# A change to a kernel

A Trainium2 kernel in raw Bass. Each change is traced through the code before it is run; then its result is given, and at the end why.

## The inputs

From the reference program:

~~~python
D_MODEL = 1024
BATCH = 1
SEQ = 256
DEPTH = 1
GDN_HEADS = 8
GDN_DK = 128
GDN_DV = 128
GDN_CONV = 4
GDN_CHUNK = 64
DIL_PATTERN = ((128, 1), (512, 4), (2048, 16))
DIL_HEADS_PER_GROUP = 4
DIL_HD = 128
DIL_BLOCK = 128
N_EXPERTS = 64
TOP_K = 8
N_GROUPS = 8
TOPK_GROUPS = 4
D_EXPERT = 256
D_SHARED = 256
ROUTE_SCALE = 2.5
MOE_TOKEN_BLOCK = 512
EPS = 1e-6
GDN_QK_W = GDN_HEADS * GDN_DK
GDN_V_W = GDN_HEADS * GDN_DV
N_DIL_GROUPS = len(DIL_PATTERN)
DIL_HEADS = N_DIL_GROUPS * DIL_HEADS_PER_GROUP
DIL_W = DIL_HEADS * DIL_HD
DIL_OUT_W = DIL_HEADS_PER_GROUP * DIL_HD
SPLIT_WIDTHS = (GDN_QK_W, GDN_QK_W, GDN_V_W, GDN_V_W, GDN_HEADS, GDN_HEADS,
                DIL_W, DIL_W, DIL_W, D_MODEL, D_MODEL)
IN_W = sum(SPLIT_WIDTHS)
SPLIT_OFFSETS = tuple(sum(SPLIT_WIDTHS[:i + 1]) for i in range(len(SPLIT_WIDTHS) - 1))
DEPTH_2 = 2
N_MIXERS = 2
N_META = 16
N_HEADS = 8
HEAD_DIM = D_MODEL // (2 * N_HEADS)
V_DIM = 2 * HEAD_DIM
CONV_WIDTH = 3
CONV_GROUPS = 8
def setup_inputs(seed=0):
    out = dict(first_inputs(seed))
    for name, value in second_inputs(seed + 1).items():
        if name != "x":
            out[name + "_2"] = value
    return out
def setup_inputs(seed=0):
    import zlib
    import numpy as np
    out = dict(_drawn_inputs(seed))
    spreads = {}
    factors = {'dil_q_norm_g': 3.562, 'dil_k_norm_g': 3.084}
    for name, (base, spread) in spreads.items():
        noise = np.random.default_rng([zlib.crc32(name.encode()), seed]).standard_normal(out[name].shape)
        drawn = base * np.exp(spread * noise) if base else spread * noise
        out[name] = __import__('jax').numpy.asarray(drawn.astype(out[name].dtype))
    for name, factor in factors.items():
        out[name] = (out[name] * factor).astype(out[name].dtype)
    return out
~~~

## The kernel

This version passes the check below. Parts that the changes do not touch are left out, as marked.

~~~python
from contextlib import ExitStack
import concourse.bass as bass
import numpy as np
from concourse import mybir
ALU = mybir.AluOpType
ACT = mybir.ActivationFunctionType
AX = mybir.AxisListType
F32 = mybir.dt.float32
F32R = mybir.dt.float32r
P = 128
D = 1024
KB = 8
T = 256
META = 16
L = T + META
# ... lines 16 to 26 left out
NDENSE = 16
NMID = 16
NRARE = NE - NDENSE - NMID
CAP = 64
NIT = NRARE // 2
LAST = NIT - 1
# ... lines 33 to 38 stand in the diff
LEVELS = [1, 2, 4, 8, 16, 32, 64]
CONST = {"cn": [("ident", 128), ("ones", 128), ("tri", 128), ("eps", 1)],
         "cg": [("pm1", 128), ("pm2", 128), ("lo1", 128)] + [(f"up{s}", 128) for s in LEVELS],
# ... lines 42 to 45 left out
def columns(table):
    at, out = 0, {}
    for name, n in table:
        out[name] = (at, n)
        at += n
    return out, at
def constants():
# ... lines 53 to 55 left out
    def low(a, b, s):
        return (a // (2 * s) == b // (2 * s)) & (a // s % 2 == 1) & (b // s % 2 == 0)
# ... lines 58 to 80 left out
def slot_key(n):
    p, j = SLOTS[n]
    return ("w_in", j if p is None else 4 * j + p)
def mid(q):
    return NDENSE + q
def rare(q):
    return NDENSE + NMID + 2 * q
def stream_plan():
# ... lines 89 to 95 left out
    out += [(n, NE) for n in ("w_eg", "w_eu", "w_ed")]
    out += [("w_eg", 0), ("w_eu", 0), ("s_eg", rare(0)), ("s_eg", rare(0) + 1), ("w_ed", 0), ("s_eu", rare(0)), ("s_eu", rare(0) + 1)]
    out += [("w_eg", mid(0)), ("w_eu", mid(0)), ("w_eg", 1), ("w_ed", mid(0)), ("w_eu", 1)]
    for q in range(NIT):
# ... lines 100 to 109 stand in the diff
    for p in range(1, 4):
        out += [("w_in2", p), ("w_in2", 4 + p), ("w_in2", 8 + p)]
# ... lines 112 to 126 left out
def moving(key):
    return (key[0] == "w_in" and 28 <= key[1] < 34) or (key[0] == "w_in2" and 8 <= key[1] < 12) or \
        (key[0] in ("w_eg", "w_eu") and NDENSE <= key[1] < NDENSE + NMID)
# ... lines 130 to 139 left out
def square_counts():
    at, out = {"A": 0, "D": 0, "P": 0}, {}
# ... lines 142 to 149 left out
def low_counts():
    at, out = {"D": 0, "P": 0}, {}
# ... lines 152 to 163 left out
def bank_uses():
    at, out = {"evA": 0, "evD": 0}, {}
# ... lines 166 to 174 left out
def weave(mains, side, num, den, head=0):
    n = 0
    mains = list(mains)
    while mains:
        for g in list(mains):
            if next(g, mains) is mains:
# ... lines 181 to 191 left out
            next(side, None)
def drain(g):
# ... lines 194 to 199 stand in the diff
        "dec_act": ["bat", "ea", "e1", "ln", "kdf", "egc"],
        "dec_dve": ["gg0", "beta", "g", "gc", "kd0", "nbeg"],
        "sil_act": [("sil", p, j) for p, j in SLOTS if p is not None and j < 3],
        "tap_act": [("tap", p, j) for p, j in SLOTS if p is not None and j < 3],
# ... lines 204 to 213 left out
        "moe_pe": [("dn", i, m) for i in range(NDENSE + 1) for m in range(2)] + [("tr", k) for k in range(KB)],
        "moe_act": [x for i in range(NDENSE + 1) for x in (("si", i), ("ah", i))],
# ... lines 216 to 236 stand in the diff
    for d in range(2):
        lists[f"delta{d}_pe"] = [(x, r) for r in range(2) for x in
# ... lines 239 to 241 left out
        lists[f"delta{d}_act"] = [(x, r) for r in range(2) for x in
                                  ["eA", "eD", "eX", "AT"] + [("PB", s) for s in LV]
                                  + [(n, m) for n in ("u0", "S1", "u1", "sq", "std", "yh") for m in range(2)]]
# ... lines 245 to 248 left out
        lists[f"delta{d}_pool"] = [(x, r) for r in range(2) for x in
                                   ["A0", "M0", ("UO", 2), ("qd", 0), ("qd", 1)] + [("UO", s) for s in LV[1:]]
                                   + [("yl", 0), ("yl", 1)]]
        lists[f"da{d}_pe"] = [(x, r) for r in range(2) for i in range(2) for x in
                              [("sc", i)] + [("tr", i, j) for j in range(i + 1)] + [("pv", i)]]
        lists[f"da{d}_act"] = [(x, r) for r in range(2) for i in range(2) for x in
                               [("ex", i)] + [("pt", i, j) for j in range(i + 1)] + [("yh", i)]]
        lists[f"da{d}_dve"] = [(x, r) for r in range(2) for i in range(2) for x in
                               [("ms", i, j) for j in range(i + 1)] + [("nm", i), ("pw", i), ("yl", i)]]
# ... lines 258 to 270 left out
    lists.update(att_pe=pe, att_act=act, att_dve=dve, att_pool=pool)
# ... lines 272 to 281 left out
def second_uses():
    at, out = {"act": 0, "dve": 0}, {}
# ... lines 284 to 290 left out
        self.e, self.S, self.own, self.n, self.seen, self.made = e, S, own, 0, {}, {}
    def wait_ge(self, name, value):
        if name in EVT:
            value = EVT[name][value]
        if self.seen.get(name, 0) < value:
            self.e.wait_ge(self.S[name], value)
            self.seen[name] = value
    def then_inc(self, ins, name, event=None):
        self.made[name] = self.made.get(name, 0) + 1
        if event is not None:
            want = EVT[name][event] if name in EVT else event
            assert want == self.made[name], (name, event, want, self.made[name])
        ins.then_inc(self.S[name], 1)
# ... lines 304 to 309 left out
def program(nc, ins, out):
# ... lines 311 to 313 left out
    with ctx:
        def sb(name, cols, dt=F32, scope=ctx):
            return scope.enter_context(nc.sbuf_tensor(name, [P, cols], dt))[:, :]
        def sbr(name, cols, scope=ctx):
            return sb(name + "_h", cols, F32R, scope), sb(name + "_l", cols, F32R, scope)
        S = {}
# ... lines 320 to 322 left out
        sems("act", "dve", "pool", "sm", "x", "cn", "wba", "cg", "cd", "wr", "ck", "lamd", "c2", "out", "rows0", "rows_mid", "rows_pair", "rows_back")
# ... lines 324 to 329 left out
        ps = [ctx.enter_context(nc.psum_tensor(f"ps{i}", [P, 512], F32))[:, :] for i in range(8)]
# ... lines 331 to 336 left out
        sums = [sb(f"sums{i}", KB * L, scope=sy)[:, 0:2 * D].rearrange("p (t c) -> p t c", t=2) for i in range(2)]
# ... lines 338 to 357 left out
        def cn(name, rows=P, n=None):
# ... lines 359 to 416 left out
        ACC = [sb(f"acc{i}", 1024, scope=sx) for i in range(2)]
        SEL = sb("sel", 512, F32R, sx).rearrange("p (t n) -> p t n", t=2)
        ST = [sb(f"selt{i}", 256, F32R, sx) for i in range(2)]
        HM = tuple(a.rearrange("p (k n) -> p k n", k=KB) for a in sbr("hm", 1024, sx))
# ... lines 421 to 426 left out
        YP = sbr("yp", 1024, sx)
        YPS = [(YP, YP)] * LAST + [(YP, tuple(a.rearrange("p k n -> p (k n)") for a in HM))]
# ... lines 429 to 472 left out
        def ck(n, rows=P):
            o, w = CK[n]
            return ck_t[0:rows, o:o + w]
        def f32(ap):
            return ap.bitcast(F32)
# ... lines 478 to 498 left out
        def row_bank(q, j, m):
            return ps[(0 if q == LAST and j else 1) + 2 * m]
# ... lines 501 to 518 left out
        def sync_engine(e):
# ... lines 520 to 523 left out
            def load_paired(key):
                n = PAIRED[key]
                w.wait_ge("rt_pe", "cs")
                if n >= SRAW:
                    q, j = divmod((n - SRAW) // 2, 3)
                    w.wait_ge("two_pe", ("y", q, 1) if j == 2 else ("gu", q, j))
# ... lines 530 to 547 left out
            for m in range(len(PLAN)):
# ... lines 549 to 553 left out
                if m == AT["w_in", 22]:
                    for d in range(2):
                        w.wait_ge(f"delta{d}_pool", (("yl", 1), 1))
# ... lines 557 to 564 left out
                if m == AT["w_in2", 1]:
                    w.wait_ge("used", USED[HALF["w_ed", mid(LAST)] + 1])
# ... lines 567 to 572 left out
        def tensor_engine(e):
            w = Eng(e, S, "act")
            def mm(o, a, b, start=True, stop=True, skip=False):
                return e.matmul(o, a, b, start=start, stop=stop, skip_group_check=skip)
# ... lines 577 to 877 left out
            def dil_attention(s):
# ... lines 879 to 881 left out
                for i in range(2):
                    nk = P * (i + 1)
                    if i:
                        w.wait_ge(act, (("pt", 0, 0), r))
                        w.wait_ge(dve, (("yl", 0), r))
# ... lines 887 to 897 left out
                    w.then_inc(t, pe, (("sc", i), r))
                    yield
                    w.wait_ge(dve, (("pw", i), r))
                    if i == 0 and r:
                        w.wait_ge(dve, (("yl", 1), r - 1))
# ... lines 903 to 920 left out
            def up_gdn():
                for u in range(4):
# ... lines 923 to 925 left out
                    for m in range(2):
                        w.wait_ge("wl", h + m + 1)
                        for k in range(KB):
                            w.wait_ge(f"delta{(k // 2) % 2}_pool", (("yl", k % 2), k // 4))
# ... lines 930 to 936 left out
            def up_dil():
                for d in range(2):
                    w.wait_ge(f"da{d}_dve", (("yl", 1), 1))
# ... lines 940 to 1003 left out
            def rank_tokens():
                w.wait_ge("rt_dve", "mk")
                n = NE - NDENSE
# ... lines 1007 to 1009 left out
            def moe():
                def down(i, m, t):
                    h = HALF["w_ed", DENSE[i]]
                    c = [slice(f * T + t * P, f * T + (t + 1) * P) for f in range(2)]
                    w.wait_ge("wl", h + m + 1)
                    w.wait_ge("moe_pool", ("al", i))
                    if i == 0:
# ... lines 1017 to 1022 stand in the diff
                        w.then_inc(x, "used", USED[h + m])
                    else:
                        w.then_inc(x, "moe_pe", ("dn", i, m))
                def gate(i, f, k0=0, k1=8):
                    g = HALF["w_eg", DENSE[i]]
                    if i:
                        w.wait_ge("moe_act", ("si", i - 1))
                    if i >= 3:
                        w.wait_ge("two_act", ("gp", i - 2, 2))
                        w.wait_ge("two_dve", ("gl", i - 2, 2))
# ... lines 1033 to 1035 left out
                def up(i, f):
                    u = HALF["w_eu", DENSE[i]]
                    if i:
                        w.wait_ge("moe_dve", ("t2", i - 1))
                    if i >= 3:
                        w.wait_ge("two_act", ("gp", i - 2, 3))
                        w.wait_ge("two_dve", ("gl", i - 2, 3))
                    w.then_inc(proj(u + f, ps[2][:, f * T:(f + 1) * T], HI["ffn"], 0, 8), "used", USED[u + f])
                def gather(q, n):
                    w.wait_ge("two_dve", ("s", q))
                    if n >= 2:
                        w.wait_ge("two_act", ("gp", q, n - 2))
                        w.wait_ge("two_dve", ("gl", q, n - 2))
                    elif q and n:
                        w.wait_ge("moe_dve", ("t2", q + 1))
                    elif q:
                        w.wait_ge("moe_act", ("si", q + 1))
                    bk = gather_bank(q, n)
                    for k in (2 * n, 2 * n + 1):
                        for i in range(2):
                            for a in HT:
# ... lines 1057 to 1069 stand in the diff
                    for j, p in enumerate((mid(q), rare(q))):
                        for i in range(2):
                            t = mm(ps[1][:, 6 * j:6 * j + 6].rearrange("p (a e) -> p a e", a=3), SEL[:, i, j * P:(j + 1) * P], CW[:, i, :, p:p + 2], i == 0, i == 1)
                    w.then_inc(t, "two_pe", ("st", q))
                def gates_ups_mid(q):
                    w.wait_ge("two_act", ("w", q))
                    w.wait_ge("two_act", ("gh", q, 3))
                    w.wait_ge("two_dve", ("gl", q, 3))
                    for n, name in enumerate(("w_eg", "w_eu")):
                        h = HALF[name, mid(q)]
# ... lines 1080 to 1083 left out
                def gates_ups(q, n):
                    bk = ps[0 if q == LAST else 1]
                    if q == LAST:
# ... lines 1087 to 1093 stand in the diff
                        sem, v, x = paired(name, rare(q) + j)
                        w.wait_ge(sem, v)
# ... lines 1096 to 1099 left out
                    w.then_inc(t, "two_pe", ("gu", q, n))
                def turn(q, j):
# ... lines 1102 to 1113 stand in the diff
                    for f in range(2):
                        t = tr(bk[:, f * P:(f + 1) * P], AP[:, f * P:(f + 1) * P])
                    w.then_inc(t, "two_pe", ("at", q, j))
                def down_mid(q, m):
                    h = HALF["w_ed", mid(q)] + m
                    w.wait_ge("two_dve", ("al", q))
# ... lines 1120 to 1123 left out
                def down_two(q, m):
                    w.wait_ge("two_act", ("at", q, 1))
                    xs = []
                    for j in range(2):
                        sem, v, x = paired("s_ed", rare(q) + j)
                        w.wait_ge(sem, v)
                        xs.append(x)
                    for f in range(2):
                        for j in range(2):
# ... lines 1133 to 1138 stand in the diff
                        if j is None:
                            if k < 6:
                                w.wait_ge("two_dve", ("yl", LAST, 0, k // 4))
# ... lines 1142 to 1148 stand in the diff
                        for a in YPS[LAST][j]:
                            x = mm(o, a[:, k * P:(k + 1) * P], ST[j], False, j == 1 and a is YPS[LAST][j][1])
# ... lines 1151 to 1184 left out
                for q in range(LAST):
# ... lines 1186 to 1189 left out
                    turn(q, 0)
                    gate(d, 1, 4, 8)
# ... lines 1192 to 1197 stand in the diff
                    turn(q, 1)
                    gather(q + 1, 0)
                    gather(q + 1, 1)
                    down_two(q, 0)
# ... lines 1202 to 1207 stand in the diff
                            down(d, m, t)
                gates_ups_mid(LAST)
# ... lines 1210 to 1283 left out
            def scores(r, d):
# ... lines 1285 to 1295 left out
                w.then_inc(t, "att_pe", ("sc", r, d))
# ... lines 1297 to 1492 left out
        def scalar_engine(e):
# ... lines 1494 to 1548 left out
            def taps(n):
# ... lines 1550 to 1554 left out
                if p is None:
                    b = 2 * ((j - 34) % 4)
                    w.wait_ge(f"delta{(j - 34) // 4}_pool", (("yl", 1), 0))
# ... lines 1558 to 1622 left out
            def delta(p):
# ... lines 1624 to 1661 left out
                for m in range(2):
                    f = X["A"].rearrange("p (h m) j -> p h (m j)", h=2)[:, m, :]
                    w.wait_ge(dve, (("g1", m), r))
                    w.then_inc(copy(YH[0][:, 2 * p + m, :], f), me, (("yh", m), r))
                yield
            def project_set(o):
# ... lines 1668 to 1681 left out
                for n in (o, o + 2, o + 4):
# ... lines 1683 to 1685 left out
                    for d in range(2):
                        w.wait_ge(f"delta{d}_pool", (("yl", 1), 1))
# ... lines 1688 to 1693 left out
            def dil_attention(s):
# ... lines 1695 to 1698 left out
                for i in range(2):
# ... lines 1700 to 1709 left out
                    w.then_inc(copy(YB[0][:, s, i * P:(i + 1) * P], (x, y)[i][:, 0:P]), me, (("yh", i), r))
# ... lines 1711 to 1743 left out
            def moe():
                def gated(i):
                    g = HALF["w_eg", DENSE[i]]
                    if i:
                        w.wait_ge("moe_pool", ("al", i - 1))
                    w.wait_ge("used", USED[g + 1])
                    w.then_inc(act(AF, ps[0], ACT.Silu), "moe_act", ("si", i))
                def high(i):
                    w.wait_ge("moe_dve", ("t2", i))
                    if i:
                        w.wait_ge("used", USED[HALF["w_ed", DENSE[i - 1]] + 1])
                    w.then_inc(copy(AR[0], AF), "moe_act", ("ah", i))
                def gathered(q, n):
                    bk = m2(gather_bank(q, n))
                    c = slice(2 * n, 2 * n + 2)
                    w.wait_ge("two_pe", ("g", q, n))
                    if q:
                        w.wait_ge("two_pe", ("gu", q - 1, 1))
                    w.then_inc(copy(HG[:, c, :], bk[:, :, P:2 * P]), "two_act", ("gp", q, n))
                    if q:
                        w.wait_ge("used", USED[HALF["w_eu", mid(q - 1)]])
# ... lines 1765 to 1776 stand in the diff
                        t = act(wcol[a:b, min(n, 1):min(n, 1) + 1], w12[a:b, c:c + 1], ACT.Identity, bias=w12[a:b, c + 2:c + 3])
                        if n < 2:
                            w.chain(t)
                    w.then_inc(t, "two_act", ("w", q))
                def gated_two(q, j):
                    if j:
                        w.wait_ge("two_pe", ("gu", q, 1))
                        w.wait_ge("two_dve", ("a", q, 0))
                    else:
                        w.wait_ge("used", USED[HALF["w_eu", mid(q)]])
                        w.settle()
                        if q:
                            w.wait_ge("two_dve", ("a", q - 1, 1))
                    w.then_inc(act(AG, ps[0 if q == LAST and j else 1][:, 0:T], ACT.Silu), "two_act", ("si", q, j))
                def turned(q, j):
                    w.wait_ge("two_pe", ("at", q, j))
                    if j == 0:
                        if q:
                            w.wait_ge("used", USED[HALF["w_ed", mid(q - 1)] + 1])
                        w.then_inc(copy(ATM[0], m2(ps[3][:, 0:T])), "two_act", ("at", q, 0))
                        return
                    if q:
                        w.wait_ge("two_pe", ("y", q - 1, 1))
                    w.then_inc(copy(ATP, m2(ps[2 if q == LAST else 3][:, 0:T])), "two_act", ("at", q, 1))
                def rows(q, j, m):
                    c = slice(m * 512, (m + 1) * 512)
                    if j:
# ... lines 1804 to 1818 stand in the diff
                w.then_inc(copy(CT[0:64, :], ps[3][0:64, 0:T]), "rt_act", "lc")
                advance(g)
# ... lines 1821 to 2140 left out
        def vector_engine(e):
            w = Eng(e, S, "dve")
            def tt(o, a, b, op):
                return e.tensor_tensor(o, a, b, op)
# ... lines 2145 to 2148 left out
            def split(v):
# ... lines 2150 to 2154 left out
                w.then_inc(tt(WHL[1][:, c], x, f32(WHL[0][:, c]), ALU.subtract), "wl", v + 1)
# ... lines 2156 to 2170 left out
            def to_h(inst, name, c, gcol, shift=None, ks=range(KB), x=None):
# ... lines 2172 to 2174 left out
                def low(k):
                    q = 8 * inst + k
                    w.wait_ge("hh", q + 1)
                    w.then_inc(stt(H[1][:, k, c], TF[q % 3][:, 0:n], shift(k), f32(H[0][:, k, c]), ALU.add, ALU.subtract), *HLV[inst, k])
# ... lines 2179 to 2243 left out
            def decays():
# ... lines 2245 to 2261 left out
                w.then_inc(tt(kdf[:, 0, :], ps[7][:, 16:24], gc[:, 0, :], ALU.subtract), "dec_dve", "kd0")
# ... lines 2263 to 2266 left out
            def delta(p):
# ... lines 2268 to 2274 left out
                if r:
                    w.wait_ge(act, (("yh", 1), r - 1))
# ... lines 2277 to 2285 left out
                w.then_inc(tt(X["D2"], X["X"], bc4(cg("pm2")), ALU.subtract), me, ("D0", r))
# ... lines 2287 to 2304 left out
                w.then_inc(tt(X["N"], bc4(ident), X["N"], ALU.subtract), me, ("N", r))
# ... lines 2306 to 2315 left out
                for s in LV:
                    yield
                    if s < 64:
                        w.wait_ge(pe, (("p2", s), r))
                        w.then_inc(tt(X["M"], X["M"], b4(b1), ALU.subtract), me, (("M", s), r))
                    w.wait_ge(pe, (("p3", s), r))
                    w.then_inc(tt(X["N"], X["N"], b4(b0), ALU.subtract), me, (("N", s), r))
# ... lines 2323 to 2347 left out
            def project_set(o):
# ... lines 2349 to 2355 left out
                for j in range(6):
# ... lines 2357 to 2369 left out
                    for d in range(2):
                        w.wait_ge(f"delta{d}_pool", (("yl", 1), 1))
# ... lines 2372 to 2384 left out
            def dil_attention(s):
# ... lines 2386 to 2390 left out
                for i in range(2):
# ... lines 2392 to 2394 left out
                    w.wait_ge(pe, (("sc", i), r))
# ... lines 2396 to 2410 left out
                    w.wait_ge(act, (("yh", i), r))
                    w.then_inc(tt(YB[1][:, s, i * P:(i + 1) * P], (x, y)[i][:, 0:P], f32(YB[0][:, s, i * P:(i + 1) * P]), ALU.subtract),
# ... lines 2413 to 2531 left out
            def place_tokens():
# ... lines 2533 to 2541 left out
                w.then_inc(ts(mks, cms[:, :, NDENSE:NE], 0.0, ALU.is_gt), "rt_dve", "mk")
# ... lines 2543 to 2552 left out
            def moe():
                router = route()
                def total(i, m, t):
                    ex = DENSE[i]
                    a, bk = ACC[t][:, m * 512:(m + 1) * 512], ps[4 + 2 * m + t]
                    if t:
                        w.wait_ge("used", USED[HALF["w_ed", ex] + m])
                    else:
# ... lines 2561 to 2570 stand in the diff
                    w.then_inc(tt(AF, AF, ps[2], ALU.mult), "moe_dve", ("t2", i))
                def choose(q):
                    if q:
                        w.wait_ge("two_pe", ("st", q - 1))
# ... lines 2575 to 2581 left out
                    w.then_inc(t, "two_dve", ("s", q))
                def gathered(q, n):
                    c = slice(2 * n, 2 * n + 2)
                    w.wait_ge("two_act", ("gh", q, n))
                    w.then_inc(tt(HM[1][:, c, :], m2(gather_bank(q, n))[:, :, 0:P], f32(HM[0][:, c, :]), ALU.subtract), "two_dve", ("gl", q, n))
                def product_two(q, j):
                    w.wait_ge("two_act", ("si", q, j))
                    if j:
                        w.wait_ge("two_pe", ("at", q, 0))
                    elif q:
                        w.wait_ge("two_pe", ("at", q - 1, 1))
                    w.wait_ge("two_act", ("w", q))
                    w.then_inc(stt(AP, AG, wcol[:, j:j + 1], ps[0 if q == LAST and j else 1][:, T:2 * T], ALU.mult, ALU.mult), "two_dve", ("a", q, j))
# ... lines 2595 to 2606 stand in the diff
                    if q > 1:
                        w.wait_ge("rows_pair", 16 * (q - 1))
# ... lines 2609 to 2619 stand in the diff
                order_experts()
                advance(g + 1)
# ... lines 2622 to 2631 left out
                g, u, dn = (HALF[n, 0] for n in ("w_eg", "w_eu", "w_ed"))
# ... lines 2633 to 2647 left out
                for q in range(LAST):
                    d = q + 2
                    mg, mu, md = (HALF[n, mid(q)] for n in ("w_eg", "w_eu", "w_ed"))
                    dg, du, dd = (HALF[n, DENSE[d]] for n in ("w_eg", "w_eu", "w_ed"))
                    advance(mg)
                    advance(mg + 1)
                    advance(mu)
# ... lines 2655 to 2664 stand in the diff
                    advance(du + 1)
                    product_two(q, 1)
                    product(d)
# ... lines 2668 to 2675 stand in the diff
                    for t in range(2):
                        total(d, 1, t)
                mg, mu, md = (HALF[n, mid(LAST)] for n in ("w_eg", "w_eu", "w_ed"))
# ... lines 2679 to 2696 stand in the diff
                    w.then_inc(stt(R[:, j, X0], ps[BACK[j]][:, 0:T], mod[:, 40 + j:41 + j], R[:, j, X0], ALU.mult, ALU.add), "rm", j + 1)
                    if j:
# ... lines 2699 to 2765 left out
            def largest(r, d):
# ... lines 2767 to 2769 left out
                w.wait_ge("att_pe", ("sc", r, d))
# ... lines 2771 to 2783 left out
            def largest_few(r):
# ... lines 2785 to 2788 left out
                w.then_inc(tt(t4, t4, wide(SV[9][0:2, 0:4]), ALU.subtract), "att_dve", ("tm", r))
# ... lines 2790 to 2854 left out
            def attend_last():
# ... lines 2856 to 2873 left out
                for d in range(2):
                    w.wait_ge("att_act", ("oh", 3, d))
                    w.settle()
                    w.then_inc(tt(OT[1][:, 6 + d, XL], OF[d], f32(OT[0][:, 6 + d, XL]), ALU.subtract), "att_dve", ("ol", 3, d))
# ... lines 2878 to 3042 left out
        def gpsimd_engine(e):
            w = Eng(e, S, "pool")
            def tt(o, a, b, op):
                return e.tensor_tensor(o, a, b, op)
# ... lines 3047 to 3054 left out
            def delta(p):
# ... lines 3056 to 3061 left out
                if r:
                    w.wait_ge(me, (("yl", 1), r - 1))
# ... lines 3064 to 3069 left out
                w.then_inc(tt(X["M"], bc4(ident), X["M"], ALU.subtract), me, ("M0", r))
# ... lines 3071 to 3088 left out
                for m in range(2):
                    h = 2 * p + m
                    w.wait_ge(act, (("yh", m), r))
                    w.then_inc(tt(YH[1][:, h, :], fs[m], f32(YH[0][:, h, :]), ALU.subtract), me, (("yl", m), r))
# ... lines 3093 to 3107 left out
            def moe():
                def low(i):
                    w.wait_ge("moe_act", ("ah", i))
                    if i:
                        w.wait_ge("used", USED[HALF["w_ed", DENSE[i - 1]] + 1])
                    w.then_inc(tt(AR[1], AF, f32(AR[0]), ALU.subtract), "moe_pool", ("al", i))
                def add_rows(q, j, name):
                    w.wait_ge("two_act", ("yh", q, j, 1))
                    w.wait_ge("two_dve", ("ix", q))
                    at = bass.IndirectOffsetOnAxis(ap=index[q % 2][:, j:j + 1], axis=0)
                    e.indirect_dma_start(acc_rows, at, rows_[j], None, compute_op=ALU.add).then_inc(S[name], 16)
                low(0)
                w.chain(e.memset(rows_[0], 0.0))
                w.settle()
                for n in range(SPARE // P + 1):
# ... lines 3123 to 3143 stand in the diff
                        w.wait_ge("att_act", ("oh", r - 1, d))
                        w.then_inc(tt(OT[1][:, 2 * r - 2 + d, XL], OF[d], f32(OT[0][:, 2 * r - 2 + d, XL]), ALU.subtract), "att_pool", ("ol", r - 1, d))
# ... lines 3146 to 3156 left out
            def mlp(layer):
                c, n = LAYER[layer]
                for b in range(32):
                    w.wait_ge("xh", 32 * layer + b + 1)
                    w.then_inc(tt(X2[1][:, b, c], MF[(32 * layer + b) % 3][:, 0:n], f32(X2[0][:, b, c]), ALU.subtract), "xl", 32 * layer + b + 1)
# ... lines 3162 to 3165 left out
            def conv_in():
                for k in range(KB):
# ... lines 3168 to 3174 left out
                    w.then_inc(tt(OT[1][:, k, X0], y_[:, X0], f32(OT[0][:, k, X0]), ALU.subtract), "cvl", k + 1)
# ... lines 3176 to 3180 left out
            w.then_inc(tt(wb_[1], wba, f32(wb_[0]), ALU.subtract), "wbl", 1)
# ... lines 3182 to 3185 left out
            for n in range(4):
                w.wait_ge("mgh", n + 1)
                w.then_inc(tt(YH[1][:, 2 * n:2 * n + 2, :], GB[:, 2 * n:2 * n + 2, :], f32(YH[0][:, 2 * n:2 * n + 2, :]), ALU.subtract), "mgl", n + 1)
# ... lines 3189 to 3193 left out
            w.then_inc(tt(wr_[1], wrr, f32(wr_[0]), ALU.subtract), "wrl", 1)
# ... lines 3195 to 3284 left out
~~~

## The check

Each version is built for the chip and then run in the instruction-level simulator with its race detector on. The run must end, and the outputs must be finite and agree with the reference within bounds. A version can fail by a data race, a semaphore race, a deadlock, NaN or inf, wrong values, a read of memory that it has not written, or a refusal by the build. The simulator fills memory that was never written with NaN and refuses most reads of bytes that still belong to an earlier tile.

## Change 1, to the kernel above

~~~diff
--- before.py
+++ after.py
@@ -33,6 +33,7 @@
 SRAW = 4
 SPARE = 2 * T
 SPAN = 1024
+ADDED = LAST - 1
 SMALL = [("c", 8), ("b_ada", 48), ("g_mix", 8), ("g_ffn", 8), ("conv", 96), ("gdn_g", 1),
          ("dq_g", 1), ("dk_g", 1), ("norm2", 64), ("conv2", 24), ("subln", 1),
          ("a_log", 8), ("dt", 8), ("rbias", 64)]
@@ -100,10 +101,10 @@
         d = q + 1
         out += [("w_ed", d)] if q < LAST else []
         if q < LAST:
-            out += [("w_eg", mid(q + 1)), ("w_eu", mid(q + 1))] + ([("w_eg", d + 1)] if q + 1 < LAST else []) + [("w_ed", mid(q + 1))]
+            out += [("w_eg", mid(q + 1)), ("w_eu", mid(q + 1))] + ([("w_eg", d + 1)] if q + 1 < LAST else [])
         if q == LAST:
             out += [("w_in2", 0), ("w_in2", 4), ("w_in2", 8)]
-        out += [("s_ed", rare(q)), ("s_ed", rare(q) + 1)]
+        out += [("s_ed", rare(q)), ("s_ed", rare(q) + 1)] + ([("w_ed", mid(q + 1))] if q < LAST else [])
         if q < LAST:
             out += [("s_eg", rare(q + 1)), ("s_eg", rare(q + 1) + 1)] + ([("w_eu", d + 1)] if q + 1 < LAST else [])
             out += [("s_eu", rare(q + 1)), ("s_eu", rare(q + 1) + 1)]
@@ -194,6 +195,8 @@
     for _ in g:
         pass
 LV = LEVELS[1:]
+def by_pe(q, events):
+    return events if q >= ADDED else []
 def event_tables():
     lists = {
         "dec_pe": ["ba", "baT", "tri"],
@@ -216,21 +219,22 @@
         "moe_dve": [x for i in range(NDENSE + 1) for x in [("t2", i)] + [("acc", i, m, t) for m in range(2) for t in range(2)]],
         "moe_pool": [("al", i) for i in range(NDENSE + 1)],
         "two_pe": [("g", 0, n) for n in range(4)] + [("st", 0)]
-                  + [x for q in range(LAST) for x in [("at", q, 0), ("gu", q, 0), ("gu", q, 1), ("at", q, 1)]
-                     + [("g", q + 1, 0), ("g", q + 1, 1), ("y", q, 0), ("y", q, 1), ("g", q + 1, 2), ("g", q + 1, 3), ("st", q + 1)]]
+                  + [x for q in range(LAST) for x in [("at", q, 0), ("gu", q, 0)] + by_pe(q, [("sc", q, 0, 0), ("sc", q, 0, 1)]) + [("gu", q, 1), ("at", q, 1)]
+                     + [("g", q + 1, 0), ("g", q + 1, 1), ("y", q, 0), ("y", q, 1), ("g", q + 1, 2), ("g", q + 1, 3)]
+                     + by_pe(q, [("sc", q, 1, m, t) for m in range(2) for t in range(2)]) + [("st", q + 1)]]
                   + [("gu", LAST, 0), ("at", LAST, 0), ("gu", LAST, 1), ("at", LAST, 1), ("y", LAST, 0), ("y", LAST, 1)],
         "two_act": [x for n in range(4) for x in (("gp", 0, n), ("gh", 0, n))] + [("w", 0)]
                    + [x for q in range(LAST) for x in [("si", q, 0), ("at", q, 0), ("yh", q, 0, 0), ("yh", q, 0, 1), ("si", q, 1), ("at", q, 1)]
                       + [y for n in range(2) for y in (("gp", q + 1, n), ("gh", q + 1, n))] + [("yh", q, 1, 0), ("yh", q, 1, 1)]
-                      + [y for n in range(2, 4) for y in (("gp", q + 1, n), ("gh", q + 1, n))] + ([("st", LAST)] if q + 1 == LAST else []) + [("w", q + 1)]]
+                      + [y for n in range(2, 4) for y in (("gp", q + 1, n), ("gh", q + 1, n))] + by_pe(q + 1, [("st", q + 1)]) + [("w", q + 1)]]
                    + [("si", LAST, 0), ("at", LAST, 0), ("si", LAST, 1), ("yh", LAST, 0, 0), ("at", LAST, 1)]
                    + [("yh", LAST, 0, 1), ("yh", LAST, 1, 0), ("yh", LAST, 1, 1)],
         "two_dve": [("s", 0)] + [("gl", 0, n) for n in range(4)]
-                   + [x for q in range(LAST) for x in [("a", q, 0), ("al", q), ("ix", q), ("s", q + 1), ("a", q, 1)]
-                      + [("gl", q + 1, n) for n in range(4)]]
+                   + [x for q in range(LAST) for x in [("a", q, 0), ("al", q)] + ([] if by_pe(q, [1]) else [("ix", q)]) + by_pe(q, [("yl", q, 0, 0), ("yl", q, 0, 1)])
+                      + [("s", q + 1), ("a", q, 1), ("gl", q + 1, 0), ("gl", q + 1, 1)] + by_pe(q, [("yl", q, 1, 0), ("yl", q, 1, 1)])
+                      + [("gl", q + 1, 2), ("gl", q + 1, 3)] + by_pe(q, [("tot", q, m, t) for m in range(2) for t in range(2)])]
                    + [("a", LAST, 0), ("al", LAST), ("a", LAST, 1), ("yl", LAST, 0, 0), ("yl", LAST, 0, 1), ("yl", LAST, 1, 0), ("yl", LAST, 1, 1)],
-        "sum_pool": [0, 1],
-        "sum_dve": [0, 1],
+        "sum_dve": [(t, j) for j in range(2) for t in range(2)],
         "lam_act": ["ex"],
         "lam_dve": ["sum", "lam"],
     }
@@ -1017,6 +1021,8 @@
                         w.wait_ge("rt_act", ("ht", 7))
                     else:
                         w.wait_ge("moe_dve", ("acc", i - 1, m, t))
+                        if i - 2 >= ADDED:
+                            w.wait_ge("two_dve", ("tot", i - 2, m, t))
                     for f in range(2):
                         x = mm3(ps[4 + 2 * m + t], tuple(a[:, c[f]] for a in AR), blk(h + m, f, 512), f == 0, f == 1)
                     if t:
@@ -1057,13 +1063,18 @@
                                 c = i * 1024 + k * P
                                 t = mm(bk[:, (k % 2) * 256:(k % 2 + 1) * 256], a[:, c:c + P], SEL[:, i, :], i == 0 and a is HT[0], i == 1 and a is HT[1])
                     w.then_inc(t, "two_pe", ("g", q, n))
+                def rows_out(q, j, m):
+                    if q < ADDED:
+                        w.wait_ge("two_act", ("yh", q, j, m))
+                    else:
+                        w.wait_ge("two_dve", ("yl", q, j, m))
                 def places(q):
                     if q:
-                        w.wait_ge("two_act", ("yh", q - 1, 1, 1))
+                        rows_out(q - 1, 1, 1)
                     else:
                         w.wait_ge("two_act", ("gp", 0, 3))
                         w.wait_ge("two_dve", ("gl", 0, 3))
-                    if q == LAST:
+                    if q >= ADDED:
                         for j in range(2):
                             for i in range(2):
                                 tr(ps[3][:, (2 * j + i) * P:(2 * j + i + 1) * P], f32(SEL[:, i, j * P:(j + 1) * P]))
@@ -1087,7 +1098,7 @@
                         w.wait_ge("moe_act", ("si", NDENSE))
                         w.wait_ge("two_dve", ("gl", q, 2))
                     else:
-                        w.wait_ge("two_act", ("yh", q, 0, 0))
+                        rows_out(q, 0, 0)
                     w.wait_ge("two_act", ("gp", q, 3))
                     name, xs = ("s_eg", "s_eu")[n], []
                     for j in range(2):
@@ -1102,12 +1113,12 @@
                     bk = ps[2 if q == LAST and j else 3]
                     w.wait_ge("two_dve", ("a", q, j))
                     if j == 0:
-                        if q == LAST:
+                        if q >= ADDED:
                             w.wait_ge("two_act", ("st", q))
                         elif q:
-                            w.wait_ge("two_act", ("yh", q - 1, 1, 1))
+                            rows_out(q - 1, 1, 1)
                     elif q < LAST:
-                        w.wait_ge("two_act", ("yh", q, 0, 1))
+                        rows_out(q, 0, 1)
                     else:
                         w.wait_ge("moe_dve", ("t2", NDENSE))
                         w.wait_ge("two_dve", ("gl", q, 3))
@@ -1133,6 +1144,17 @@
                             t = mm(row_bank(q, 1, m)[CAP * j:CAP * j + CAP, :], ATP[:, f, CAP * j:CAP * j + CAP],
                                    xs[j][:, (2 * m + f) * 512:(2 * m + f + 1) * 512], f == 0, f == 1, True)
                     w.then_inc(t, "two_pe", ("y", q, m))
+                def scatter(q, j, m):
+                    w.wait_ge("two_dve", ("yl", q, j, m))
+                    for t in range(2):
+                        if j == 0:
+                            w.wait_ge("moe_dve", ("acc", q + 1, m, t))
+                        for a in YP:
+                            x = mm(ps[4 + 2 * m + t], ST[j][:, t * P:(t + 1) * P], a[:, m * 512:(m + 1) * 512], j == 0 and a is YP[0], j == 1 and a is YP[1])
+                        if j:
+                            w.then_inc(x, "two_pe", ("sc", q, 1, m, t))
+                        elif t:
+                            w.then_inc(x, "two_pe", ("sc", q, 0, m))
                 def back(k, parts):
                     o = ps[BACK[k]][:, 0:T]
                     for j in parts:
@@ -1142,7 +1164,10 @@
                             else:
                                 w.wait_ge("two_dve", ("yl", LAST, 1, k - 6))
                             for t in range(2):
-                                w.wait_ge("sum_dve", t)
+                                w.wait_ge("sum_dve", (t, 1))
+                                for m in range(2):
+                                    w.wait_ge("moe_dve", ("acc", NDENSE, m, t))
+                                    w.wait_ge("two_dve", ("tot", LAST - 1, m, t))
                                 mm(o[:, t * P:(t + 1) * P], ACC[t][:, k * P:(k + 1) * P], ident, t == 0, False)
                             continue
                         w.wait_ge("two_dve", ("yl", LAST, j, k // 4))
@@ -1192,6 +1217,9 @@
                     down_mid(q, 0)
                     down_mid(q, 1)
                     gates_ups(q, 0)
+                    if q >= ADDED:
+                        scatter(q, 0, 0)
+                        scatter(q, 0, 1)
                     up(d, 0)
                     gates_ups(q, 1)
                     up(d, 1)
@@ -1202,6 +1230,9 @@
                     down_two(q, 1)
                     gather(q + 1, 2)
                     gather(q + 1, 3)
+                    if q >= ADDED:
+                        scatter(q, 1, 0)
+                        scatter(q, 1, 1)
                     places(q + 1)
                     for m in range(2):
                         for t in range(2):
@@ -1765,12 +1796,13 @@
                     w.then_inc(copy(HM[0][:, c, :], bk[:, :, 0:P]), "two_act", ("gh", q, n))
                 def places(q):
                     w.wait_ge("two_pe", ("st", q))
-                    if q == LAST:
+                    if q >= ADDED:
                         w.chain(copy(ST[0], ps[3][:, 0:256]))
                         w.then_inc(copy(ST[1], ps[3][:, 256:512]), "two_act", ("st", q))
                     if q:
                         w.wait_ge("two_dve", ("a", q - 1, 1))
-                        w.wait_ge("two_dve", ("ix", q - 1))
+                        if q <= ADDED:
+                            w.wait_ge("two_dve", ("ix", q - 1))
                     w.chain(copy(w12, ps[1][:, 0:12]))
                     w.settle()
                     for n, (a, b, c) in enumerate(((0, P, 0), (0, CAP, 6), (CAP, P, 7))):
@@ -1804,15 +1836,20 @@
                         w.wait_ge("two_pe", ("y", q, m))
                     else:
                         w.wait_ge("used", USED[HALF["w_ed", mid(q)] + m])
-                    if q < LAST:
+                    if q < ADDED:
                         if q == 0:
                             w.wait_ge("rows0", 80)
                         else:
                             w.wait_ge(("rows_mid", "rows_pair")[j], 16 * q)
                         w.then_inc(copy(rows_[j][:, c], row_bank(q, j, m)), "two_act", ("yh", q, j, m))
                         return
-                    if j == 0:
-                        w.wait_ge("rows_mid", 16 * LAST)
+                    if q == ADDED:
+                        if j == 0:
+                            w.wait_ge("rows_mid", 16 * ADDED)
+                        else:
+                            w.wait_ge("two_pe", ("sc", q, 0, m))
+                    elif j == 0:
+                        w.wait_ge("two_pe", ("sc", ADDED, 1, m, 1))
                     w.then_inc(copy(YPS[q][j][0][:, c], row_bank(q, j, m)), "two_act", ("yh", q, j, m))
                 g, u, dn = (HALF[n, NE] for n in ("w_eg", "w_eu", "w_ed"))
                 w.wait_ge("rt_pe", "lg")
@@ -2561,10 +2598,17 @@
                         w.wait_ge("moe_pe", ("dn", i, m))
                     if i:
                         w.wait_ge("moe_dve", ("acc", i - 1, m, t))
+                        if i - 2 >= ADDED:
+                            w.wait_ge("two_dve", ("tot", i - 2, m, t))
                         x = stt(a, bk, cms[:, t, ex:ex + 1], a, ALU.mult, ALU.add)
                     else:
                         x = e.tensor_copy(a, bk)
                     w.then_inc(x, "moe_dve", ("acc", i, m, t))
+                def total_two(q, m, t):
+                    a = ACC[t][:, m * 512:(m + 1) * 512]
+                    w.wait_ge("two_pe", ("sc", q, 1, m, t))
+                    w.wait_ge("moe_dve", ("acc", q + 1, m, t))
+                    w.then_inc(tt(a, a, ps[4 + 2 * m + t], ALU.add), "two_dve", ("tot", q, m, t))
                 def product(i):
                     w.wait_ge("moe_act", ("si", i))
                     w.wait_ge("used", USED[HALF["w_eu", DENSE[i]] + 1])
@@ -2595,12 +2639,12 @@
                 def turned(q):
                     w.wait_ge("two_act", ("at", q, 0))
                     w.then_inc(tt(ATM[1], m2(ps[3][:, 0:T]), f32(ATM[0]), ALU.subtract), "two_dve", ("al", q))
-                def rows(j, m):
+                def rows(q, j, m):
                     c = slice(m * 512, (m + 1) * 512)
-                    w.wait_ge("two_act", ("yh", LAST, j, m))
-                    if j == 0:
-                        w.wait_ge("rows_pair", 16 * LAST)
-                    w.then_inc(tt(YPS[LAST][j][1][:, c], row_bank(LAST, j, m), f32(YPS[LAST][j][0][:, c]), ALU.subtract), "two_dve", ("yl", LAST, j, m))
+                    w.wait_ge("two_act", ("yh", q, j, m))
+                    if q == ADDED and j == 0:
+                        w.wait_ge("rows_pair", 16 * ADDED)
+                    w.then_inc(tt(YPS[q][j][1][:, c], row_bank(q, j, m), f32(YPS[q][j][0][:, c]), ALU.subtract), "two_dve", ("yl", q, j, m))
                 def number_rows(q):
                     at = w12.rearrange("p (j a) -> p j a", j=2)[:, :, 4]
                     w.wait_ge("two_act", ("w", q))
@@ -2609,11 +2653,11 @@
                     w.chain(stt(free, at, 0.0, ck("row")[:, 3:5], ALU.is_lt, ALU.mult))
                     w.settle()
                     w.then_inc(stt(index[q % 2], free, ck("row")[:, 2:3], at, ALU.add, ALU.add), "two_dve", ("ix", q))
-                def sum_rows(t):
-                    w.wait_ge("sum_pool", t)
+                def sum_rows(j, t):
+                    w.wait_ge("rows_back", 32)
                     for m in range(2):
-                        w.wait_ge("moe_dve", ("acc", NDENSE, m, t))
-                    w.then_inc(tt(ACC[t], ACC[t], sums[0][:, t], ALU.add), "sum_dve", t)
+                        w.wait_ge("two_dve" if j == 0 else "sum_dve", ("tot", ADDED, m, t) if j == 0 else (t, 0))
+                    w.then_inc(tt(ACC[t], ACC[t], sums[j][:, t], ALU.add), "sum_dve", (t, j))
                 g, u, dn = (HALF[n, NE] for n in ("w_eg", "w_eu", "w_ed"))
                 advance(g)
                 drain(router)
@@ -2655,10 +2699,14 @@
                     product_two(q, 0)
                     advance(mu + 1)
                     turned(q)
-                    number_rows(q)
+                    if q < ADDED:
+                        number_rows(q)
                     advance(dg)
                     advance(dg + 1)
                     advance(md)
+                    if q >= ADDED:
+                        rows(q, 0, 0)
+                        rows(q, 0, 1)
                     choose(q + 1)
                     advance(md + 1)
                     advance(du)
@@ -2668,8 +2716,15 @@
                     advance(dd)
                     gathered(q + 1, 0)
                     gathered(q + 1, 1)
+                    if q >= ADDED:
+                        rows(q, 1, 0)
+                        rows(q, 1, 1)
                     gathered(q + 1, 2)
                     gathered(q + 1, 3)
+                    if q >= ADDED:
+                        for m in range(2):
+                            for t in range(2):
+                                total_two(q, m, t)
                     for t in range(2):
                         total(d, 0, t)
                     advance(dd + 1)
@@ -2679,18 +2734,19 @@
                 advance(mg)
                 advance(mg + 1)
                 product_two(LAST, 0)
+                for j in range(2):
+                    for t in range(2):
+                        sum_rows(j, t)
                 advance(mu)
                 advance(mu + 1)
                 turned(LAST)
                 product_two(LAST, 1)
-                sum_rows(0)
-                rows(0, 0)
-                rows(0, 1)
-                sum_rows(1)
+                rows(LAST, 0, 0)
+                rows(LAST, 0, 1)
                 advance(md)
                 advance(md + 1)
-                rows(1, 0)
-                rows(1, 1)
+                rows(LAST, 1, 0)
+                rows(LAST, 1, 1)
                 advance(HALF["w_in2", 0])
                 for j in range(KB):
                     w.wait_ge("moe_pe", ("tr", j))
@@ -3123,21 +3179,18 @@
                     e.dma_start(acc_rows[n * P:(n + 1) * P, :], rows_[0]).then_inc(S["rows0"], 16)
                 low(1)
                 w.wait_ge("rows0", 16 * (SPARE // P + 1))
-                for q in range(LAST):
+                for q in range(ADDED):
                     if q:
                         w.wait_ge("rows_pair", 16 * q)
                     add_rows(q, 0, "rows_mid")
                     low(q + 2)
                     w.wait_ge("rows_mid", 16 * (q + 1))
                     add_rows(q, 1, "rows_pair")
-                w.wait_ge("rows_pair", 16 * LAST)
+                low(ADDED + 2)
+                w.wait_ge("rows_pair", 16 * ADDED)
                 w.wait_ge("two_pe", ("g", LAST, 3))
                 for j in range(2):
                     e.dma_start(sums[j], acc_rows[j * T:(j + 1) * T, :].rearrange("(t p) c -> p t c", p=P)).then_inc(S["rows_back"], 16)
-                w.wait_ge("rows_back", 32)
-                for t in range(2):
-                    a, b = sums[0][:, t], sums[1][:, t]
-                    w.then_inc(tt(a, a, b, ALU.add), "sum_pool", t)
             def attend(r):
                 if r:
                     for d in range(2):
~~~

### Trace

1. The hunks, in order.
- Constant: `ADDED = LAST - 1`. NE = 64 gives NRARE = 32, NIT = 16, LAST = 15, ADDED = 14.
- `stream_plan`: `("w_ed", mid(q + 1))` moves behind the two `s_ed` entries.
- `by_pe` and the event tables: `sc`, `yl`, `tot` and an extra `st` for q = 14; `ix` dropped for q = 14; `sum_pool` removed; `sum_dve` becomes four events.
- PE `down`: a wait on `tot` for i = 16. `rows_out` picks `yh` or `yl`. `places`, `gates_ups` and `turn` use it.
- PE `scatter`: ST and YP into ps[4..7]. `back` waits for `(t, 1)`, `acc` and `tot`.
- ACT `places` writes ST for q = 14 and 15; `rows` writes YP for q = 14.
- DVE: `total`, new `total_two`, `rows` with q, `sum_rows(j, t)`, and the main order.
- Pool: the scatter DMA loop ends at q = 13, `low(16)` is separate, and the addition of the two sums is gone.

2. Plan order. `load_paired` computes `divmod((n - SRAW) // 2, 3)`. For `s_ed` of q = 1, n = 10, giving (1, 0), so the load waits for `("gu", 1, 0)`. At q = 14, `s_ed` waits for `gu(14, 0)`, and the load of `w_ed mid(15)` now stands behind it on the SP queue. Is there a cycle through the splits? The relative order of the split halves is unchanged, because the only entries crossed are `s_ed`. The depth of the WHL ring and the body of `advance` are left out. No cycle can be shown from the printed lines.

3. PE event order at q = 14. The code gives `turn 0`, `gates_ups 0`, `scatter(14,0,0)`, `scatter(14,0,1)`, `gates_ups 1`, `turn 1`, gathers 0 and 1, two `down_two`, gathers 2 and 3, four `sc(14,1,m,t)`, then `st`. The table has at0, gu0, sc, sc, gu1, at1, g0, g1, y0, y1, g2, g3, four sc, st. They match, and `then_inc` asserts it. At q = 0 both `by_pe` lists are empty; at q = 13 only `by_pe(q + 1, ...)` fires in `two_act`, matching the ST copies of `places(14)`.

4. DVE event order at q = 14: a0, al, yl(0,0), yl(0,1), s(15), a1, gl0, gl1, yl(1,0), yl(1,1), gl2, gl3, four tot. The code issues exactly these, and `number_rows(14)` is skipped as `ix` is. ACT `places(15)` skips its `ix` wait through `q <= ADDED`, while `places(14)` still waits for `ix(13)`, which exists. Closed.

5. PSUM banks of the scatter. `scatter(14, 0, m)` starts a group in ps[4 + 2m + t] after `acc(15, m, t)`, so the former contents have been read. The j = 1 matmuls add to it. Nothing printed touches banks 4 to 7 between them: gates and ups use ps[0] and ps[2], and rows use ps[1] and ps[3]. `total_two` waits for `sc(14,1,m,t)`; `down(16,m,t)` waits for `tot(14,m,t)` through `i - 2 >= ADDED`. The start flag clears bits over the written bank's quadrants only, as the Trainium skill's page "PSUM — Partial Sum Buffer" says, and each group has its own bank. Closed.

6. ps[3] in `places(14)`. It must be empty of row results of q = 13: `rows_out(13, 1, 1)` waits for `yh`, and only ACT reads them there. For `places(15)` it waits for `yl(14,1,1)`, since DVE reads too. `turn(14, 0)` waits for `two_act ("st", 14)`, so ACT has copied the transposes. Closed.

7. ST and YP lifetimes. ACT writes ST for q = 15 after PE's `st(15)`, which follows `scatter(14,1,*)` in matmul order. YP[0] for (14, 1, m) waits for `sc(14,0,m)`, issued on the last matmul for that m. For (15, 0, m) it waits for `sc(14,1,m,1)`. DVE's low half follows `yh` in each case. The definition of `rows_` is left out; the waits `rows_mid` at 224 and `rows_pair` at 224 cover the last DMA reads, and the loop of 14 trips produces 224 on each. Closed.

8. Could the new waits block? DVE `rows(14,0,1)` stands before `advance(md + 1)` and needs `used` for md + 1. In the earlier text `rows(0,1)` at LAST stood before `advance(md)` itself with the same need, so `advance(v)` cannot be what first makes half v available. ACT order is `yh(14,0,*)`, si1, at1, gathers 0 and 1, `yh(14,1,*)`, gathers 2 and 3. DVE takes `rows(14,1,*)` between gathers 1 and 3, and PE issues both `down_two` before gather 2. No cycle appears in these. Pool's `low(16)` needs `ah(16)`, from `product(16)`, before DVE reaches `sum_rows`. Its readback needs `g(15,3)`, also earlier. Closed apart from the ring depth.

9. The accumulator ACC[t], write by write. `total(15)` gives `acc(15)`. `total_two(14)` waits for it and gives `tot(14)`. `total(16)` waits for `tot(14)` and rewrites ACC[t] through `stt(a, bk, cms..., a, ...)`, giving `acc(16,m,t)`. Then `sum_rows(0, t)` runs `tt(ACC[t], ACC[t], sums[0][:, t], ALU.add)`. Which wait orders it behind `acc(16)`?

10. The removed line was `w.wait_ge("moe_dve", ("acc", NDENSE, m, t))`, with NDENSE = 16. The replacement waits for `two_dve ("tot", 14, m, t)`, which precedes `total(16)`. `rows_back` at 32 depends on `g(15,3)`, `ah(16)` and the older DMAs, all independent of `acc(16)`. The highest `moe_dve` value waited for by DVE is `acc(15,1,1)`, inside `total_two(14,1,1)`.

11. Could an indirect path supply it? `product_two(15, 0)` waits for `si(15,0)`, `at(14,1)` and `w(15)`. Its PE chain is `gates_ups_mid(15)`, whose printed waits name `w(15)`, `gh(15,3)` and `gl(15,3)`, all before `total(16)`. `used` for the mid halves shows that PE finished `down(16)`. The printed part of `split` increments `wl` but shows no self-wait; its other lines are left out. No printed line closes the path.

12. Does queue order suffice? The Vector engine issues in order, but the Trainium skill's page "VectorE: DVE Perf Modes" says that the drain does not make a same-engine read-after-write safe, and that one intervening DVE op or a semaphore removes the stale read. Here `product_two` intervenes, so a chip would probably give correct numbers. The race detector looks for ordering, however, and this kernel puts an explicit `acc(i - 1)` wait in `total` despite many instructions in between. Queue order therefore gives no printed ordering for this pair.

13. The PE reader `back` does wait for `(t, 1)`, `acc(16)` and `tot(14)`, so the PE read is covered; that wait comes after the DVE pair and does not order it. `sum_rows(1, t)` waits for `sum_dve (t, 0)` and is fine. `sums[1]` is loaded before `rows_back` reaches 32, which both calls wait for.

14. The values are otherwise complete: q = 0..13 go through DRAM, q = 14 through `tot`, and q = 15 through `back`. The forecast is a data race on ACC[t] between the last `total(16, m, t)` and `sum_rows(0, t)`, where the `acc(16)` wait was replaced by an older event. Less certain is the unseen ring depth against the moved `w_ed` load, which would show as a hang.

Verdict before the run: it fails with a data race (chance of passing: 35 in 100).

### Result

The version passed the check.

## Why change 1 passed

A near version failed with a data race:

~~~text
PsumBankConflict: PSUM bank conflict (core 0): DVE READ(ps4) and the earlier PE WRITE(ps4) both use PSUM bank 4, partitions 0-31, and nothing orders them: the earlier instruction is PE instruction #7736 and engine DVE is only synchronized with PE instructions through #7716.
Prior Instruction I-8791 :  PE Matmult out=[dt.float32@ps4_set:[[512, 128], [1, 512]]] in=[dt.float32r@w_h_set+2560:[[4096, 128], [1, 512]], dt.float32r@ar_l_set+256:[[512, 128], [1, 128]]] start_tensor_calc=False stop_tensor_calc=True tile_size=(128, 128) tile_position=(0, 0)  update:S[s_moe_pe]++1
[cut]
~~~

From that version to this one:

~~~diff
--- before.py
+++ after.py
@@ -1022,4 +1022,6 @@
                     else:
                         w.wait_ge("moe_dve", ("acc", i - 1, m, t))
+                        if i - 2 >= ADDED:
+                            w.wait_ge("two_dve", ("tot", i - 2, m, t))
                     for f in range(2):
                         x = mm3(ps[4 + 2 * m + t], tuple(a[:, c[f]] for a in AR), blk(h + m, f, 512), f == 0, f == 1)
~~~

The riskiest place is ps[4..7], shared by `scatter`, `total_two` and the next `down`. `down(16, m, t)` opens a new group where `total_two(14, m, t)` must first have read. The guard is `w.wait_ge("two_dve", ("tot", i - 2, m, t))`.

Without it, the newest DVE read of ps[4] that `down(16, 0, 0)` waits for is `acc(15, 0, 0)`, which is older than the `tot` event. The message fits exactly. #7736 reads `ar_l` at 256 (f = 1, t = 0) and updates `s_moe_pe`, so it ends `down(16, 0, 0)`. Counting back 6 matmuls (taking `mm3` as three each), 8 instructions of `places(15)` and 6 of the remaining scatters gives #7716, the one carrying `sc(14,1,0,0)`. The DVE reader is therefore very likely `total_two(14, 0, 0)`. The rule comes from the message and the PSUM page: two engines on one bank and quadrant must be ordered.

For ACC, `total_two` waits for `acc(15)` and `total(16)` for `tot(14)`. `sum_rows(0, t)` comes after `total(16)` on the same queue, with `product_two(15, 0)` between. The DVE page reports that one intervening DVE op removes the stale read. Whether its `si(15,0)` wait also closes a path from a DVE increment later than the totals cannot be read from the printed lines.

On a chip. No chip run of this version is shown, and a pass in the simulator leaves that open.

The trace in hindsight. The forecast was wrong. Steps 11 and 12 went wrong. They turned "No printed line closes the path" into a race.

Step 11 did look for an indirect path, through `si(15,0)` and the `wl` increments of `split`, but it took the lack of a printed one as evidence of a race. The body of `advance`, which would show which half it splits and when, is left out, so such a path through an increment by a later DVE instruction is neither shown nor excluded. The near run's wording, "synchronized with PE instructions through #7716", fits such prefix ordering. Whether the checker used such a path or plain queue order is not pinned.

Step 12 also read the `acc(i - 1)` wait in `total` as proof that this pair needs one; it proves only that the author placed one there. Step 5 closed the bank hazard correctly with the right line. The ring-depth hang of step 2 did not occur in the simulator.

To carry over. When a second accumulation reuses another group's PSUM bank, check that the next writer waits for the newest reader's event. When a same-engine wait is dropped, look for round trips through later increments before forecasting a race.
